# A change to a kernel

A Trainium2 kernel in raw Bass. Each change is traced through the code before it is run; then its result is given, and at the end why.

## The inputs

From the reference program:

~~~python
D_MODEL = 1024
BATCH = 1
SEQ = 512
DEPTH = 2
NORM_EPS = 1e-6
D_FF = 2816
D_MIX = D_MODEL
MLA_HEADS = 8
MLA_NOPE_DIM = 64
MLA_ROPE_DIM = 32
MLA_V_DIM = 64
MLA_QK_DIM = MLA_NOPE_DIM + MLA_ROPE_DIM
MLA_Q_RANK = 256
MLA_KV_RANK = 128
MLA_WIDTH = MLA_HEADS * MLA_V_DIM
ROPE_THETA = 10000.0
Q_BLOCK = 128
CONV_WIDTH = D_MIX // 4
CONV_KERNEL = 31
HY_WIDTH = D_MIX - MLA_WIDTH - CONV_WIDTH
HY_ORDER = 2
HY_SHORT_KERNEL = 3
HY_EMB_DIM = 33
HY_FILTER_DIM = 64
HY_FAST_DECAY_PCT = 0.3
HY_SLOW_DECAY_PCT = 1.5
HY_DECAY_TARGET = 1e-2
HY_FILTER_OUT = HY_ORDER * 2 * HY_WIDTH
IN_MLA_Q = MLA_Q_RANK
IN_MLA_KV = MLA_KV_RANK
IN_MLA_KPE = MLA_ROPE_DIM
IN_CONV = 2 * CONV_WIDTH
IN_HY = (HY_ORDER + 1) * HY_WIDTH
OFF_Q = 0
OFF_KV = OFF_Q + IN_MLA_Q
OFF_KPE = OFF_KV + IN_MLA_KV
OFF_CONV = OFF_KPE + IN_MLA_KPE
OFF_HY = OFF_CONV + IN_CONV
IN_COLS = OFF_HY + IN_HY
DEPTH_2 = 1
MEM_LEN = 256
HEAD_DIM = 64
NSA_HEADS = 16
NSA_KV_GROUPS = 4
CMP_LEN = 32
CMP_STRIDE = 16
def setup_inputs(seed=0):
    out = dict(first_inputs(seed))
    for name, value in second_inputs(seed + 1).items():
        if name != "x":
            out[name + "_2"] = value
    return out
def setup_inputs(seed=0):
    import zlib
    import numpy as np
    out = dict(_drawn_inputs(seed))
    spreads = {}
    factors = {'conv_ln_b': 2.895,
     'hy_filt_freq': 5.54,
     'g_mix_2': 3.128,
     'cmp_pos_k_2': 64.0,
     'cmp_pos_v_2': 64.0,
     'b_rg_a_2': 33.855,
     'b_rg_i_2': 8.0,
     'g_mem_2': 8.0,
     'g_mlp_2': 10.204,
     'g_final_2': 8.065,
     'conv_b_2': 3.632}
    for name, (base, spread) in spreads.items():
        noise = np.random.default_rng([zlib.crc32(name.encode()), seed]).standard_normal(out[name].shape)
        drawn = base * np.exp(spread * noise) if base else spread * noise
        out[name] = __import__('jax').numpy.asarray(drawn.astype(out[name].dtype))
    for name, factor in factors.items():
        out[name] = (out[name] * factor).astype(out[name].dtype)
    return out
~~~

## The kernel

This version passes the check below. Parts that the changes do not touch are left out, as marked.

~~~python
# ... lines 1 to 3 stand in the diff
import concourse.bass as bass
from concourse import mybir
F32 = mybir.dt.float32
F32R = mybir.dt.float32r
I32 = mybir.dt.int32
ALU = mybir.AluOpType
ACT = mybir.ActivationFunctionType
AX = mybir.AxisListType
P = 128
T = 512
TB = T // P
D = 1024
KC = D // P
# ... lines 17 to 21 left out
QK = NOPE + ROPE
# ... lines 23 to 25 left out
HYC = 256
HYF = 64
EMB = 33
MEM = 256
HEADS2, GROUPS = 16, 4
HD = 64
NCMP = (T - 32) // 16 + 1
# ... lines 33 to 38 stand in the diff
MAGIC = 1.5 * 2.0 ** 23
TWO_PI = (6.28125, 1.93500518798828125e-3, 3.0199159819567e-7)
NEG = -1e30
# ... lines 42 to 49 left out
    at, places = 0, {}
# ... lines 51 to 58 left out
def stream():
    first = {8: 0, 10: 0, 12: 0}
    out = []
    def add(k, n):
        out.append((k, first[k], n))
        first[k] += n
    def ffn(parts, per):
        for part in parts:
            add(8, per * part)
            add(part, 8)
    for _ in range(DEPTH):
        ffn(PARTS, 2)
        add(8, 14)
        add(8, 8)
# ... lines 73 to 81 stand in the diff
class Walk:
# ... lines 83 to 85 left out
    def gemm(self):
        self.n += 1
        self.m += 1
        return self.n - 1, self.m - 1
    def small(self):
        self.aux += 1
        self.m += 1
        return self.aux - 1, self.m - 1
# ... lines 94 to 98 left out
def build(nc, d):
    places, ncols = column_places()
    plan, _ = stream()
    ctx = ExitStack()
    with ctx:
# ... lines 104 to 106 left out
        K1 = 1024
        KB2 = T * 4
        X_AT, U_AT, RING_AT = 0, 16 * K1, 48 * K1
        H_AT = 96 * K1
        TMP_AT = 144 * K1
# ... lines 112 to 114 left out
        u_hi = place("u_hi", [P, KC, T], F32R, U_AT)
        u_lo = place("u_lo", [P, KC, T], F32R, U_AT + 16 * K1)
# ... lines 117 to 121 left out
        sq = [place(f"sq{i}", [P, T], F32, TMP_AT + i * KB2) for i in range(2)]
# ... lines 123 to 125 left out
        sg = [place(f"sg{i}", [P, T], F32, TMP_AT + (7 + i) * KB2) for i in range(2)]
        htmp = [place(f"htmp{i}", [P, T], F32, TMP_AT + (9 + i) * KB2) for i in range(2)]
        cosq = place("cosq", [P, T], F32, ROPE_AT)
        sinq = place("sinq", [P, T], F32, ROPE_AT + KB2)
        cols = place("cols", [P, ncols], F32, SMALL_AT)
        at = SMALL_AT + (ncols * 4 + 31) // 32 * 32
        ident = place("ident", [P, P], F32, at)
        ones = place("ones", [P, P], F32, at + 512)
        rot = place("rot", [P, P], F32, at + 1024)
        mx, nb, sums, e0, ri = (place(name, [P, 8, 8], F32, at + 1536 + 256 * k)
                                for k, name in enumerate(("mx", "nb", "sums", "e0", "ri")))
        assert at + 1536 + 5 * 256 <= 175 * K1
        R_AT = 175 * K1
        def mid(name, shape, at, dt=F32):
            return place(name, shape, dt, at)
# ... lines 141 to 173 left out
        pt = [mid(f"pt{i}", [P, 1, TB, P], U_AT + 2 * i * K1) for i in range(4)]
        y2 = mid("y2", [P, KC, T], R_AT)
        gm0 = mid("gm0", [P, KC, T], R_AT + 16 * K1)
# ... lines 177 to 181 left out
        rw = mid("rw", [P, T], H_AT + 29 * K1)
# ... lines 183 to 197 stand in the diff
        v2 = mid("v2", [P, 2, TB, 2, P], H_AT + 32 * K1)
        c_raw = mid("c_raw", [P, 4, T], H_AT + 40 * K1)
        w_c1 = mid("w_c1", [P, 16, 256], U_AT)
        c_dup = mid("c_dup", [P, GROUPS, T], U_AT + 16 * K1)
# ... lines 202 to 210 stand in the diff
        cmask = mid("cmask", [P, TB, CPAD], TMP_AT + 3 * KB2 + 768)
        causal = mid("causal", [P, P], TMP_AT + 3 * KB2 + 1280)
        cos_c = mid("cos_c", [HD, 2, GROUPS * NCMP], TMP_AT + 8 * KB2 + 768)
        out_t = mid("out_t", [P, KC, T], H_AT)
        psum = ctx.enter_context(nc.psum_tensor("psum", [P, 8 * T], F32))
        banks = [psum[:, T * i:T * i + T] for i in range(8)]
        ring = banks[0:4]
        score = [psum[:, T * i:T * i + 2 * T].rearrange("p (b n) -> p b n", b=2) for i in (4, 2)]
# ... lines 219 to 224 stand in the diff
        w_hi_ready = sem("w_hi_ready")
        w_split = sem("w_split")
        gemm_done = sem("gemm_done")
        aux_done = sem("aux_done")
        taken = [sem(f"taken{i}") for i in range(4)]
# ... lines 230 to 241 left out
        vec_ready = sem("vec_ready")
        act_ready = sem("act_ready")
        rope_done = sem("rope_done")
        s_full = sem("s_full")
        s_max = sem("s_max")
        exp_done = sem("exp_done")
        p_norm = sem("p_norm")
        t_full = sem("t_full")
        t_taken = sem("t_taken")
        pv_done = sem("pv_done")
        o_taken = sem("o_taken")
        consts_in = sem("consts_in")
        small_in = sem("small_in")
# ... lines 255 to 257 left out
        act_tick = sem("act_tick")
        out_written = sem("out_written")
        block = ctx.enter_context(nc.Block())
        def col(name, layer, k, rows=P):
            c = places[(name, layer) if layer is not None else name] + k
            return cols[0:rows, c:c + 1]
        def wait_taken(eng, m, i=None):
            eng.wait_ge(taken[m % 4], at_turn(m // 4 + 1, 1, i))
        def weights(n, k):
            hi = w_hi[n % SPLIT][:, 0:k * P].rearrange("p (k n) -> p k n", n=P)
            lo = w_lo[n % SPLIT][:, 0:k * P].rearrange("p (k n) -> p k n", n=P)
            return hi, lo
# ... lines 270 to 272 left out
        def unit(**kw):
            kw["rows"] = slice(0, P) if kw["kind"] == "cmp" else \
                slice(HD * (kw["head"] % 2), HD * (kw["head"] % 2) + HD)
            kw["closes"] = kw["kind"] == "cmp" or kw["head"] % 2 == 1 and kw["i"] == ORDER[-1]
            kw["opens"] = kw["kind"] == "cmp" or kw["head"] % 2 == 0 and kw["i"] == ORDER[0]
            kw["alone"] = kw["kind"] == "cmp"
            kw["chunks"] = [(t, 2 * CPAD) for t in range(TB)] if kw["kind"] == "cmp" else \
                [(c, P) for c in range(kw["n"] // P)]
            return kw
# ... lines 282 to 292 left out
        def nsa_units(compressed):
            out = []
# ... lines 295 to 301 stand in the diff
                                    gate=gates[:, :, 3 * hp:3 * hp + 6]
                                    .rearrange("p t (e k) -> p t e k", k=3)[:, :, :, 0]))
                    continue
                for i in ORDER:
                    n = P * (i + 1)
                    for h in (hp, hp + 1):
                        r = slice(HD * (h % 2), HD * (h % 2) + HD)
                        q = q2[r, h // 2, P * i:P * i + P]
                        out.append(unit(head=h, i=i, kind="pair", scale=HD ** -0.5, n=n, keep=prob2, pt=pt2,
                                        qk=[(b, q, k2[r, b, g, 0:n]) for b in range(2)],
                                        v=[[v2[:, b, j, g // 2, HD * (g % 2):HD * (g % 2) + HD]
                                            for j in range(i + 1)] for b in range(2)],
                                        gate=gates[:, i, 3 * h + 1:3 * h + 3]))
            return out
        def parts_of(units, s):
            return sum(len(u["v"]) for u in units[0:max(s, 0)])
# ... lines 318 to 377 left out
        def _(pe):
            w = Walk()
            def open_bank(m, i=None):
                if i is not None or m >= 4:
                    pe.wait_ge(taken[m % 4], at_turn(m // 4, 1, i))
                return ring[m % 4]
# ... lines 384 to 393 left out
            def of_u(ready=None):
                n, m = w.gemm()
                multiply(n, open_bank(m)[:, :], KC, lambda c: u_hi[:, c, :], lambda c: u_lo[:, c, :],
                         ready=ready)
# ... lines 398 to 442 left out
            def attention(units):
# ... lines 444 to 446 left out
                for s in range(len(units) + VALUES):
# ... lines 448 to 456 left out
                    if 0 <= s - TURN < len(units):
# ... lines 458 to 460 left out
                        for b in range(len(u["v"])):
                            pe.wait_ge(p_norm, p + b + 1)
# ... lines 463 to 474 stand in the diff
                        u, k = units[s - VALUES], u0 + s - VALUES
                        out = product[w.item % 2][u["rows"], :]
                        pe.wait_ge(t_taken, p0 + parts_of(units, s - VALUES + 1))
                        if w.item >= 2:
                            pe.wait_ge(o_taken, w.item - 1)
# ... lines 480 to 482 left out
                    elif s >= VALUES and (s - VALUES) % 2 == 1:
# ... lines 484 to 488 left out
                        for b in range(nb_):
                            for c in range(nc_):
                                last = b == nb_ - 1 and c == nc_ - 1
                                for u, k in both:
# ... lines 493 to 495 left out
                                    if last:
# ... lines 497 to 502 stand in the diff
            def rope_product(raw, rows, cols_, m_raw):
# ... lines 504 to 643 left out
                def project(j, i):
                    ready = u_arrives if i is None and j == 0 else None
                    multiply(w.n + j, open_bank(w.m + j, i)[:, :], KC, lambda c: u_hi[:, c, :],
                             lambda c: u_lo[:, c, :], i, ready, order=(4, 5, 6, 7, 0, 1, 2, 3))
# ... lines 648 to 666 left out
            for t in range(KC):
# ... lines 668 to 672 left out
                for k in range(2):
                    a, m = w.small()
                    pe.matmul(open_bank(m)[:, :], w_ra[:, k, t, :], xc[t % 2][:, :], start=True,
# ... lines 676 to 682 stand in the diff
            for k in range(2):
# ... lines 684 to 686 left out
            for k in range(2):
# ... lines 688 to 691 left out
                for tc in range(2):
                    for c in range(KC):
                        for q, (a_, b_) in enumerate(((mem_hi, hi), (mem_lo, hi), (mem_hi, lo))):
                            mm = pe.matmul(out[:, P * tc:P * tc + P], a_[:, c, P * tc:P * tc + P], b_[:, c, :],
                                           start=(c == 0 and q == 0), stop=(c == KC - 1 and q == 2),
                                           skip_group_check=True)
# ... lines 698 to 718 stand in the diff
                    rope_product(htmp[(k - 1) % 2][:, :], P, T, prev)
# ... lines 720 to 733 left out
            wait_taken(pe, src)
# ... lines 735 to 744 stand in the diff
                hid = []
# ... lines 746 to 764 left out
                else:
# ... lines 766 to 771 left out
                    mm.then_inc(aux_done, 1)
# ... lines 773 to 779 stand in the diff
                multiply(w.n + j, open_bank(w.m + j, i)[:, :], KC, lambda c: u_hi[:, c, :],
# ... lines 781 to 786 left out
        def _(act):
            w = Walk()
            def done(n, i=None):
                act.wait_ge(gemm_done, at_turn(n + 1, 4, i))
            def take(dst, src, m, func=ACT.Copy, **kw):
                return act.activation(dst, src, func, **kw).then_inc(taken[m % 4], 1)
            def small_load(dst, src):
                act.dma_start(dst, src).then_inc(small_in, 16)
                w.loads += 1
# ... lines 796 to 879 left out
            def attention(units):
                u0, p0 = w.unit, w.part
                for s in range(len(units) + TURN):
                    if s < len(units):
                        u, k = units[s], u0 + s
                        n, j = u["n"], k % 8
                        keep, sc = u["keep"][k % 4], score[s % 2]
                        act.wait_ge(s_max, k + 1)
# ... lines 888 to 901 stand in the diff
                    if s >= TURN:
                        u, k = units[s - TURN], u0 + s - TURN
                        p = p0 + parts_of(units, s - TURN)
                        if k >= 4:
                            act.wait_ge(pv_done, k - 3)
                        for b in range(len(u["v"])):
                            act.wait_ge(t_full, p + b + 1)
                            nch, rows = len(u["chunks"]), u["chunks"][0][1]
# ... lines 910 to 915 stand in the diff
            def small_done(a):
                act.wait_ge(aux_done, a + 1)
# ... lines 918 to 1065 left out
            for t in range(KC):
# ... lines 1067 to 1084 left out
                act.activation(th[:, :], rs[:, :], ACT.Tanh, scale=lamt[:, 7, t:t + 1]).then_inc(act_ready, 1)
# ... lines 1086 to 1101 stand in the diff
                take(kx[:, k, :], ring[m % 4][:, 0:MEM], m)
            for k in range(2):
                n, m = w.gemm()
# ... lines 1105 to 1125 stand in the diff
                        act.wait_ge(rope_done, w.rope)
# ... lines 1127 to 1139 left out
            take(sg[0][0:48, :], ring[m % 4][0:48, :], m, ACT.Sigmoid)
# ... lines 1141 to 1164 stand in the diff
                    small_done(a)
# ... lines 1166 to 1172 left out
                else:
                    for e in range(2):
# ... lines 1175 to 1177 left out
                        if e == 0:
                            act.activation(dst, src, ACT.Copy)
# ... lines 1180 to 1186 stand in the diff
            w.split += KC
# ... lines 1188 to 1193 left out
        def _(dve):
            w = Walk()
            links = [0]
            def step(ins):
                links[0] += 1
                ins.then_inc(dve_link, 1)
                return links[0]
            def link(ins):
                dve.wait_ge(dve_link, step(ins))
            def done(n, i=None):
                dve.wait_ge(gemm_done, at_turn(n + 1, 4, i))
            def small_done(a):
                dve.wait_ge(aux_done, a + 1)
            def arrived(ins):
                w.vec += 1
                return ins.then_inc(vec_ready, 1)
# ... lines 1210 to 1366 left out
            def rotate(raw, outs, cos, sin, rows, cols_, m_raw):
# ... lines 1368 to 1379 left out
                for k, (out, r0) in enumerate(outs):
# ... lines 1381 to 1384 left out
                    ins = dve.tensor_tensor(out, a_, b_, ALU.add)
# ... lines 1386 to 1388 left out
            def attention(units, take_tile):
                u0, p0, i0 = w.unit, w.part, w.item
                for s in range(len(units) + VALUES + 1):
                    if s < len(units):
# ... lines 1393 to 1395 left out
                        dve.wait_ge(s_full, k + 1)
                        if u["kind"] == "plain":
# ... lines 1398 to 1411 stand in the diff
                            mask = cmask[:, :, :].unsqueeze(2).broadcast_to([P, TB, 2, CPAD])
                            link(dve.tensor_tensor(each, each, mask, ALU.add))
                            link(dve.tensor_reduce(mx[:, j, :], rows_, AX.X, ALU.max))
# ... lines 1415 to 1421 stand in the diff
                    if 0 <= s - 1 < len(units):
# ... lines 1423 to 1425 left out
                        dve.wait_ge(exp_done, p0 + parts_of(units, s))
                        if u["kind"] == "plain":
# ... lines 1428 to 1443 stand in the diff
                            inv = ri[:, j, :].rearrange("p (t e) -> p t e", e=2)
                            link(dve.tensor_tensor(inv, inv, u["gate"], ALU.mult))
                            dve.tensor_tensor(rows_, rows_,
                                              ri[:, j, :].unsqueeze(2).broadcast_to([P, 2 * TB, CPAD]),
                                              ALU.mult).then_inc(p_norm, 1)
                    if s > VALUES and units[s - VALUES - 1]["closes"]:
                        dve.wait_ge(pv_done, u0 + s - VALUES)
                        if w.item:
# ... lines 1452 to 1457 stand in the diff
                def c(name, k, rows=P):
# ... lines 1459 to 1472 left out
                def convolve(count):
                    for tap in range(taps[0], taps[0] + count):
                        for t in range(2):
# ... lines 1476 to 1481 left out
                            else:
                                ins = dve.scalar_tensor_tensor(acc, src, c("conv_w", TAPS * t + tap), acc,
# ... lines 1484 to 1696 left out
            for t in range(KC):
# ... lines 1698 to 1713 left out
                link(dve.tensor_tensor_scan(rh[:, :], ra[:, :], isg[:, :], 0.0, ALU.mult, ALU.add))
# ... lines 1715 to 1722 stand in the diff
                 lows=[mem_lo[:, k, :] for k in range(KC)], highs=[mem_hi[:, k, :] for k in range(KC)], size=MEM)
# ... lines 1724 to 1744 stand in the diff
                    if item < 4:
# ... lines 1746 to 1750 left out
                prev = this
# ... lines 1752 to 1766 stand in the diff
# ... lines 1767 to 1775 left out
                if side == 0:
                    dve.wait_ge(small_in, 16 * w.loads)
                    flat = GROUPS * NCMP
                    rotate(htmp[0][0:HD, 0:flat],
# ... lines 1780 to 1790 stand in the diff
# ... lines 1791 to 1816 left out
    rot2 = np.zeros((P, P), f)
# ... lines 1818 to 1831 left out
    cc, sc = tables(np.arange(NCMP) * 16 + 31, HD)
    k["cos_c"] = np.stack([np.tile(cc, (1, GROUPS)), np.tile(sc, (1, GROUPS))], 1)
# ... lines 1834 to 1849 left out
    end = np.arange(NCMP) * 16 + 31
    cmask = np.full((T, CPAD), NEG)
# ... lines 1852 to 1859 left out
        gate, up, down = (a[f"{name}_w_{x}"][i] for x in ("gate", "up", "down"))
        first = 0
        for part in PARTS:
# ... lines 1863 to 1889 left out
    first = 0
    for part in PARTS2:
# ... lines 1892 to 1951 left out
~~~

## The check

Each version is built for the chip and then run in the instruction-level simulator with its race detector on. The run must end, and the outputs must be finite and agree with the reference within bounds. A version can fail by a data race, a semaphore race, a deadlock, NaN or inf, wrong values, a read of memory that it has not written, or a refusal by the build. The simulator fills memory that was never written with NaN and refuses most reads of bytes that still belong to an earlier tile.

## Change 1, to the kernel above

~~~diff
--- before.py
+++ after.py
@@ -1,3 +1,4 @@
+import itertools
 import math
 from contextlib import ExitStack
 import numpy as np
@@ -33,6 +34,10 @@
 CPAD = 32
 XHEADS = 4
 PARTS2 = (12, 12, 8)
+BLOCKS2 = (("gm2", 8), ("k", 4), ("q", 8), ("v", 4), ("g", 1), ("c", 4), ("gm0", 8))
+BESIDE = {4 * p + j: b for p in range(8) for j, b in enumerate(
+    ((("q", p + 1),) if p < 7 else (None,)) + (("gm0", p),) +
+    ((("gm2", 2 * p), ("gm2", 2 * p + 1)) if p < 4 else (("c", p - 4), None))) if b is not None}
 RING = 4
 SPLIT = 2
 SLOT = 12 * P
@@ -73,9 +78,13 @@
         ffn(PARTS, 2)
     add(8, 24)
     add(8, 6)
-    add(8, 8)
-    add(8, 21)
-    add(8, 8)
+    at = {}
+    for name, count in BLOCKS2:
+        at[name] = first[8]
+        first[8] += count
+    for name, i in [("k", i) for i in range(4)] + [("q", 0)] + [("v", i) for i in range(4)] + [("g", 0)] + \
+            [BESIDE[s] for s in sorted(BESIDE)]:
+        out.append((8, at[name] + i, 1))
     add(8, 8)
     ffn(PARTS2, 1)
     return out, first
@@ -183,15 +192,16 @@
         ra = mid("ra", [P, T], H_AT + 31 * K1)
         rh = mid("rh", [P, T], H_AT + 35 * K1)
         lamt = mid("lamt", [P, 8, KC], H_AT + 37 * K1)
-        mem_t = mid("mem_t", [P, KC, MEM], R_AT + 20 * K1)
+        mem_t = mid("mem_t", [P, KC, MEM], R_AT + 24 * K1)
         mem_hi = mid("mem_hi", [P, KC, MEM], H_AT + 8 * K1, F32R)
         mem_lo = mid("mem_lo", [P, KC, MEM], H_AT + 16 * K1, F32R)
         kx = mid("kx", [P, 2, MEM], H_AT + 24 * K1)
         vx = mid("vx", [P, 2, MEM], H_AT + 26 * K1)
         qx = mid("qx", [P, 2, T], H_AT + 28 * K1)
-        ox = mid("ox", [P, 2, T], H_AT + 32 * K1)
-        w_xo = mid("w_xo", [P, 2, D], H_AT + 36 * K1)
-        gm2 = [mid(f"gm2{i}", [P, T], H_AT + (44 + 2 * i) * K1) for i in range(2)]
+        ox = mid("ox", [P, 2, T], H_AT + 40 * K1)
+        w_xo = mid("w_xo", [P, 2, D], R_AT + 24 * K1)
+        gm2 = sg[1]
+        ptc = [mid(f"ptc{i}", [P, 1, TB, P], U_AT + 2 * i * K1) for i in range(4)]
         ptx = [mid(f"ptx{i}", [P, 1, TB, P], R_AT + (16 + 2 * i) * K1) for i in range(4)]
         q2 = mid("q2", [P, KC, T], H_AT)
         k2 = mid("k2", [P, 2, GROUPS, T], H_AT + 16 * K1)
@@ -202,9 +212,9 @@
         c_blk = mid("c_blk", [P, 16, GROUPS, NCMP], U_AT + 24 * K1)
         c_hid = mid("c_hid", [P, 2, GROUPS * NCMP], TMP_AT + 7 * KB2)
         w_c2 = mid("w_c2", [P, 2, HD], TMP_AT + 8 * KB2)
-        prob2 = [mid(f"prob2{i}", [P, 2, T], U_AT + 4 * i * K1) for i in range(4)]
-        pt2 = [mid(f"pt2{i}", [P, 2, TB, P], (H_AT + 40 * K1, U_AT + 16 * K1)[i // 2] + 4 * (i % 2) * K1)
-               for i in range(4)]
+        prob2 = [[mid(f"prob2{i}{b}", [P, T], RING_AT + (2 * i + b) * SLOT * 4 + KC * P * 4) for b in range(2)]
+                 for i in range(4)]
+        pt2 = [mid(f"pt2{i}", [P, 2, TB, P], TMP_AT + (4 + 2 * i) * KB2) for i in range(2)]
         k_cmp = mid("k_cmp", [P, GROUPS, 2, CPAD], TMP_AT + 10 * KB2)
         v_cmp = mid("v_cmp", [2 * CPAD, GROUPS, 2, HD], TMP_AT + 2 * KB2)
         gates = mid("gates", [P, TB, 48], TMP_AT + 3 * KB2)
@@ -219,6 +229,8 @@
         product = banks[0:2]
         turned = banks[6:8]
         gg, isg, th = (banks[4], banks[7]), banks[5], banks[6]
+        beside = (banks[0], banks[6])
+        pair_out, pair_turned = banks[1], banks[7]
         def sem(name):
             return ctx.enter_context(nc.semaphore(name))
         w_loaded = [sem(f"w_loaded{i}") for i in range(RING)]
@@ -295,7 +307,8 @@
             for hp in range(0, HEADS2, 2):
                 g = hp // (HEADS2 // GROUPS)
                 if compressed:
-                    out.append(unit(head=hp, i=None, kind="cmp", scale=HD ** -0.5, n=None, keep=prob2, pt=pt2,
+                    out.append(unit(head=hp, i=None, kind="cmp", scale=HD ** -0.5, n=None,
+                                    keep=[k_[0] for k_ in prob2], pt=ptc,
                                     qk=[(i, q2[:, hp // 2, P * i:P * i + P],
                                          k_cmp[:, g, :, :].rearrange("p e n -> p (e n)")) for i in range(TB)],
                                     v=[v_cmp[:, g, :, :].rearrange("p e c -> p (e c)")],
@@ -463,12 +476,7 @@
                             if p + b >= 2:
                                 pe.wait_ge(t_taken, p + b - 1)
                             for c, rows in u["chunks"]:
-                                if u["kind"] == "plain":
-                                    src = keep[:, P * c:P * c + P]
-                                elif u["kind"] == "pair":
-                                    src = keep[:, b, P * c:P * c + P]
-                                else:
-                                    src = keep[:, 0, rows * c:rows * c + rows]
+                                src = keep[:, rows * c:rows * c + rows]
                                 mm = pe.transpose(turned[(p + b) % 2][0:rows, P * c:P * c + P], src, ident[:, :])
                             mm.then_inc(t_full, 1)
                     if s >= VALUES and units[s - VALUES]["alone"]:
@@ -497,6 +505,98 @@
                                         mm.then_inc(pv_done, 1)
                         if both[1][0]["closes"]:
                             w.item += 1
+                w.unit += len(units)
+                w.part += parts_of(units, len(units))
+                pe.wait_ge(o_taken, w.item)
+            def pairs(units):
+                u0, p0 = w.unit, w.part
+                steps = len(units) // 2
+                for m in range(w.m - 4, w.m):
+                    wait_taken(pe, m)
+                def open_beside(m):
+                    wait_taken(pe, m - 2)
+                    return beside[m % 2]
+                raw = None
+                for s in range(steps + 2):
+                    now = [(units[2 * s + e], u0 + 2 * s + e) for e in range(2)] if s < steps else []
+                    last = [(units[2 * s - 2 + e], u0 + 2 * s - 2 + e) for e in range(2)] if 1 <= s <= steps else []
+                    if now:
+                        pe.wait_ge(exp_done, p0 + parts_of(units, 2 * s))
+                        for b in range(2):
+                            for e, (u, _) in enumerate(now):
+                                mm = pe.matmul(score[e][:, b, 0:u["n"]], u["qk"][b][1], u["qk"][b][2], start=True,
+                                               stop=True, skip_group_check=True)
+                                if b == 1:
+                                    mm.then_inc(s_full, 1)
+                    chunks = iter(())
+                    m_now = None
+                    if s in BESIDE:
+                        n, m_now = w.gemm()
+                        bank = open_beside(m_now)
+                        pe.wait_ge(w_split, n + 1)
+                        hi, lo = weights(n, KC)
+                        chunks = iter(range(KC))
+                    def project(count):
+                        for c in itertools.islice(chunks, count):
+                            pe.matmul(bank[:, :], hi[:, c, :], u_hi[:, c, :], start=(c == 0), stop=False,
+                                      skip_group_check=True)
+                            pe.matmul(bank[:, :], hi[:, c, :], u_lo[:, c, :], start=False, stop=False,
+                                      skip_group_check=True)
+                            mm = pe.matmul(bank[:, :], lo[:, c, :], u_hi[:, c, :], start=False, stop=(c == KC - 1),
+                                           skip_group_check=True)
+                            if c == KC - 1:
+                                mm.then_inc(gemm_done, 1)
+                    def turn_part(e, b):
+                        u, k = last[e]
+                        p = p0 + parts_of(units, 2 * s - 2 + e) + b
+                        pe.wait_ge(p_norm, p + 1)
+                        pe.wait_ge(t_taken, p)
+                        for c, rows in u["chunks"]:
+                            mm = pe.transpose(pair_turned[:, P * c:P * c + P], u["keep"][k % 4][b][:, P * c:P * c + P],
+                                              ident[:, :])
+                        mm.then_inc(t_full, 1)
+                    project(2)
+                    if last:
+                        turn_part(0, 0)
+                    project(2)
+                    if last:
+                        turn_part(0, 1)
+                    project(1)
+                    if raw is not None:
+                        kind, t, m_raw = raw
+                        a, m = w.small()
+                        out = open_beside(m)
+                        if kind == "q":
+                            wait_taken(pe, m_raw)
+                            mm = pe.matmul(out[:, :], rot[:, :], htmp[t % 2][:, :], start=True, stop=True)
+                        else:
+                            for c in range(2):
+                                mm = pe.matmul(out[:, :], w_xo[:, c, P * t:P * t + P], ox[:, c, :], start=(c == 0),
+                                               stop=(c == 1))
+                        mm.then_inc(aux_done, 1)
+                    if last:
+                        turn_part(1, 0)
+                    project(2)
+                    if last:
+                        turn_part(1, 1)
+                    project(1)
+                    if last:
+                        pe.wait_ge(t_taken, p0 + parts_of(units, 2 * s))
+                        if last[0][0]["opens"]:
+                            pe.wait_ge(o_taken, w.item)
+                        tiles = last[0][0]["i"] + 1
+                        for b in range(2):
+                            for c in range(tiles):
+                                end = b == 1 and c == tiles - 1
+                                for u, k in last:
+                                    mm = pe.matmul(pair_out[u["rows"], P * u["i"]:P * u["i"] + P], u["v"][b][c],
+                                                   u["pt"][k % 2][:, b, c, :], start=(b == 0 and c == 0), stop=end,
+                                                   skip_group_check=True)
+                                    if end:
+                                        mm.then_inc(pv_done, 1)
+                        if last[1][0]["closes"]:
+                            w.item += 1
+                    raw = (*BESIDE[s], m_now) if s in BESIDE and BESIDE[s][0] in ("q", "gm2") else None
                 w.unit += len(units)
                 w.part += parts_of(units, len(units))
                 pe.wait_ge(o_taken, w.item)
@@ -676,7 +776,7 @@
                               stop=True).then_inc(aux_done, 1)
             w.act += 2 * KC
             w.vec += KC
-            w.loads += 1
+            w.loads += 5
             for k in range(2):
                 of_u()
             norm(KC, size=MEM)
@@ -698,21 +798,10 @@
                 mm.then_inc(gemm_done, 1)
             attention(cross_units())
             pe.wait_ge(small_in, 16 * w.loads)
-            for t in range(KC):
-                of_u()
-                a, m = w.small()
-                out = open_bank(m)
-                for c in range(2):
-                    mm = pe.matmul(out[:, :], w_xo[:, c, P * t:P * t + P], ox[:, c, :], start=(c == 0),
-                                   stop=(c == 1))
-                mm.then_inc(aux_done, 1)
-            w.vec += KC
-            w.loads += 3
-            pe.wait_ge(small_in, 16 * w.loads)
             prev = None
-            for k in range(13):
+            for k in range(6):
                 this = None
-                if k < 12:
+                if k < 5:
                     of_u()
                     this = w.m - 1
                 if prev is not None:
@@ -735,10 +824,9 @@
             for t in range(TB):
                 mm = pe.transpose(out[:, 48 * t:48 * t + 48], sg[0][0:48, P * t:P * t + P], ident[0:48, 0:48])
             mm.then_inc(aux_done, 1)
-            for k in range(4 + KC):
-                of_u()
+            pairs(nsa_units(False))
             for side in range(2):
-                w.loads += 5 if side == 0 else 2
+                w.loads += 4 if side == 0 else 2
                 pe.wait_ge(small_in, 16 * w.loads)
                 w.vec += 1
                 pe.wait_ge(vec_ready, w.vec)
@@ -773,7 +861,6 @@
                     wait_taken(pe, m)
             pe.wait_ge(rope_done, w.rope)
             attention(nsa_units(True))
-            attention(nsa_units(False))
             w.split += KC
             def project2(j, i):
                 ready = u_arrives if i is None and j == 0 else None
@@ -888,14 +975,8 @@
                         if s >= 4:
                             act.wait_ge(t_full, p0 + parts_of(units, s - 3))
                         if u["kind"] == "cmp":
-                            flat = keep[:, 0, 0:2 * TB * CPAD]
+                            flat = keep[:, 0:2 * TB * CPAD]
                             act.activation(flat, flat, ACT.Exp, scale=u["scale"]).then_inc(exp_done, 1)
-                        elif u["kind"] == "pair":
-                            act.activation(e0[:, j, 0:1], nb[:, j, 1:2], ACT.Exp).then_inc(act_tick, 1)
-                            for b in range(2):
-                                act.activation(keep[:, b, 0:n], sc[:, b, 0:n], ACT.Exp, bias=nb[:, j, b:b + 1],
-                                               scale=u["scale"], accum_out=sums[:, j, b:b + 1])\
-                                   .then_inc(exp_done, 1)
                         else:
                             act.activation(keep[:, 0:n], sc[:, 0, 0:n], ACT.Exp, bias=nb[:, j, 0:1],
                                            scale=u["scale"], accum_out=sums[:, j, 0:1]).then_inc(exp_done, 1)
@@ -910,6 +991,70 @@
                             act.activation(u["pt"][k % 4][0:rows, b, 0:nch, :],
                                            turned[(p + b) % 2][0:rows, 0:P * nch]
                                            .rearrange("p (c q) -> p c q", q=P), ACT.Copy).then_inc(t_taken, 1)
+                w.unit += len(units)
+                w.part += parts_of(units, len(units))
+                w.item += sum(u["closes"] for u in units)
+            def pairs(units):
+                u0, p0 = w.unit, w.part
+                steps = len(units) // 2
+                raw = None
+                m_out = None
+                for s in range(steps + 2):
+                    if s in BESIDE:
+                        fresh = w.gemm()
+                    if raw is not None:
+                        kind, t, n, m = raw
+                        src = beside[m % 2]
+                        done(n)
+                        if kind == "q":
+                            if t >= 2:
+                                act.wait_ge(rope_done, w.rope - 1)
+                            take(htmp[t % 2][:, :], src[:, :], m)
+                        elif kind == "gm2":
+                            if m_out is not None:
+                                wait_taken(act, m_out)
+                            take(gm2[:, :], src[:, :], m, ACT.Tanh, scale=0.5)
+                        elif kind == "gm0":
+                            take(gm0[:, t, :], src[:, :], m, ACT.Tanh, scale=0.5)
+                        else:
+                            take(c_raw[:, t, :], src[:, :], m)
+                        if kind in ("q", "gm2"):
+                            m_extra = w.small()[1]
+                            if kind == "q":
+                                w.rope += 1
+                            else:
+                                m_out = m_extra
+                    if s > max(BESIDE) + 1 and s == steps:
+                        small_load(w_c1[:, :, :], d["w_c1"][0])
+                        small_load(w_c2[:, :, :], d["w_c2"][0])
+                        small_load(cos_c[:, :, :], d["cos_c"])
+                        small_load(cmask[:, :, :], d["cmask"])
+                    for e in range(2):
+                        if 1 <= s <= steps:
+                            i = 2 * s - 2 + e
+                            u, k = units[i], u0 + i
+                            p = p0 + parts_of(units, i)
+                            if s >= 2:
+                                act.wait_ge(pv_done, u0 + 2 * s - 2)
+                            for b in range(2):
+                                act.wait_ge(t_full, p + b + 1)
+                                nch = len(u["chunks"])
+                                act.activation(u["pt"][k % 2][:, b, 0:nch, :],
+                                               pair_turned[:, 0:P * nch].rearrange("p (c q) -> p c q", q=P),
+                                               ACT.Copy).then_inc(t_taken, 1)
+                        if s < steps:
+                            u, k = units[2 * s + e], u0 + 2 * s + e
+                            j, n_ = k % 8, u["n"]
+                            keep, sc = u["keep"][k % 4], score[e]
+                            act.wait_ge(s_max, k + 1)
+                            if s >= 2:
+                                act.wait_ge(t_full, p0 + parts_of(units, 2 * s - 2))
+                            act.activation(e0[:, j, 0:1], nb[:, j, 1:2], ACT.Exp).then_inc(act_tick, 1)
+                            for b in range(2):
+                                act.activation(keep[b][:, 0:n_], sc[:, b, 0:n_], ACT.Exp, bias=nb[:, j, b:b + 1],
+                                               scale=u["scale"], accum_out=sums[:, j, b:b + 1])\
+                                   .then_inc(exp_done, 1)
+                    raw = (*BESIDE[s], *fresh) if s in BESIDE else None
                 w.unit += len(units)
                 w.part += parts_of(units, len(units))
                 w.item += sum(u["closes"] for u in units)
@@ -1086,16 +1231,21 @@
                 act.wait_ge(act_ready, w.act + 1)
                 act.activation(sqt[:, :], th[:, :], ACT.Sqrt).then_inc(act_ready, 1)
                 w.act += 2
+                if t == 2:
+                    small_load(rot[:, :], d["rot2"])
+                    small_load(cosq[:, :], d["cos2"])
+                    small_load(sinq[:, :], d["sin2"])
             w.vec += KC
             act.wait_ge(vec_ready, w.vec)
             act.wait_ge(small_in, 16 * w.loads)
-            small_load(w_xo[:, :, :], d["w_xo"])
             for k in range(2):
                 n, m = w.gemm()
                 done(n)
                 take(qx[:, k, :], ring[m % 4][:, :], m)
             norm([mem_t[:, c, :] for c in range(KC)], D, lambda c: None, [mem_hi[:, c, :] for c in range(KC)],
                  size=MEM)
+            small_load(w_xo[:, :, :], d["w_xo"])
+            small_load(causal[:, :], d["causal"])
             for k in range(2):
                 n, m = w.gemm()
                 done(n)
@@ -1105,21 +1255,9 @@
                 done(n)
                 take(vx[:, :, P * k:P * k + P], ring[m % 4][:, 0:MEM].rearrange("p (t c) -> p t c", c=P), m)
             attention(cross_units())
-            for t in range(KC):
-                n, m = w.gemm()
-                done(n)
-                if t >= 2:
-                    act.wait_ge(vec_ready, w.vec + t - 1)
-                take(gm2[t % 2][:, :], ring[m % 4][:, :], m, ACT.Sigmoid)
-                w.small()
-            w.vec += KC
-            small_load(rot[:, :], d["rot2"])
-            small_load(cosq[:, :], d["cos2"])
-            small_load(sinq[:, :], d["sin2"])
-            act.wait_ge(vec_ready, w.vec)
-            act.wait_ge(small_in, 16 * w.loads)
-            for k in range(13):
-                if k < 12:
+            act.wait_ge(o_taken, w.item)
+            for k in range(6):
+                if k < 5:
                     n, m = w.gemm()
                     done(n)
                     if k >= 2:
@@ -1141,24 +1279,12 @@
             a, m = w.small()
             small_done(a)
             take(gates[:, :, :], ring[m % 4][:, 0:48 * TB].rearrange("p (t c) -> p t c", c=48), m)
-            for k in range(4):
-                n, m = w.gemm()
-                done(n)
-                take(c_raw[:, k, :], ring[m % 4][:, :], m)
-            for k in range(KC):
-                n, m = w.gemm()
-                done(n)
-                take(gm0[:, k, :], ring[m % 4][:, :], m, ACT.Sigmoid)
+            pairs(nsa_units(False))
             for side in range(2):
                 if side == 1:
                     act.wait_ge(rope_done, w.rope)
-                small_load(w_c1[:, :, :], d["w_c1"][side])
-                small_load(w_c2[:, :, :], d["w_c2"][side])
-                if side == 0:
-                    act.dma_start(cos_c[:, :, :], d["cos_c"]).then_inc(small_in, 16)
-                    act.dma_start(cmask[:, :, :], d["cmask"]).then_inc(small_in, 16)
-                    act.dma_start(causal[:, :], d["causal"]).then_inc(small_in, 16)
-                    w.loads += 3
+                    small_load(w_c1[:, :, :], d["w_c1"][1])
+                    small_load(w_c2[:, :, :], d["w_c2"][1])
                 w.vec += 1
                 for mh in range(2):
                     a, m = w.small()
@@ -1180,7 +1306,6 @@
                         else:
                             take(dst, src, m)
             attention(nsa_units(True))
-            attention(nsa_units(False))
             act.wait_ge(o_taken, w.item)
             for c in range(KC):
                 act.activation(u_hi[:, c, :], y2[:, c, :], ACT.Copy).then_inc(u_hi_ready, 1)
@@ -1398,14 +1523,6 @@
                             link(dve.tensor_reduce(mx[:, j, 0:1], sc[:, 0, 0:n], AX.X, ALU.max))
                             dve.tensor_scalar(nb[:, j, 0:1], mx[:, j, 0:1], -u["scale"], None, ALU.mult)\
                                .then_inc(s_max, 1)
-                        elif u["kind"] == "pair":
-                            edge = sc[:, :, n - P:n]
-                            link(dve.tensor_tensor(edge, edge, causal[:, :].unsqueeze(1).broadcast_to([P, 2, P]),
-                                                   ALU.add))
-                            link(dve.tensor_reduce(mx[:, j, 0:2], sc[:, :, 0:n], AX.X, ALU.max))
-                            step(dve.tensor_scalar(nb[:, j, 0:1], mx[:, j, 0:1], -u["scale"], None, ALU.mult))
-                            dve.tensor_scalar(nb[:, j, 1:2], mx[:, j, 1:2], col("padfloor", None, u["i"]),
-                                              -u["scale"], ALU.max, ALU.mult).then_inc(s_max, 1)
                         else:
                             rows_ = sc[:, 0, 0:2 * TB * CPAD].rearrange("p (t n) -> p t n", n=CPAD)
                             each = sc[:, 0, 0:2 * TB * CPAD].rearrange("p (t e n) -> p t e n", e=2, n=CPAD)
@@ -1415,7 +1532,7 @@
                             link(dve.tensor_scalar(mx[:, j, :], mx[:, j, :], FLOOR, None, ALU.max))
                             if s >= 4:
                                 dve.wait_ge(t_full, p0 + parts_of(units, s - 3))
-                            dve.tensor_tensor(u["keep"][k % 4][:, 0, 0:2 * TB * CPAD]
+                            dve.tensor_tensor(u["keep"][k % 4][:, 0:2 * TB * CPAD]
                                               .rearrange("p (t n) -> p t n", n=CPAD), rows_,
                                               mx[:, j, :].unsqueeze(2).broadcast_to([P, 2 * TB, CPAD]),
                                               ALU.subtract).then_inc(s_max, 1)
@@ -1428,16 +1545,8 @@
                             link(dve.reciprocal(ri[:, j, 0:1], sums[:, j, 0:1]))
                             dve.tensor_scalar(keep[:, 0:n], keep[:, 0:n], ri[:, j, 0:1], None, ALU.mult)\
                                .then_inc(p_norm, 1)
-                        elif u["kind"] == "pair":
-                            link(dve.scalar_tensor_tensor(sums[:, j, 1:2], e0[:, j, 0:1],
-                                                          col("npad", None, u["i"]), sums[:, j, 1:2],
-                                                          ALU.mult, ALU.add))
-                            link(dve.reciprocal(ri[:, j, 0:2], sums[:, j, 0:2]))
-                            for b in range(2):
-                                dve.tensor_scalar(keep[:, b, 0:n], keep[:, b, 0:n], ri[:, j, b:b + 1],
-                                                  u["gate"][:, b:b + 1], ALU.mult, ALU.mult).then_inc(p_norm, 1)
                         else:
-                            rows_ = keep[:, 0, 0:2 * TB * CPAD].rearrange("p (t n) -> p t n", n=CPAD)
+                            rows_ = keep[:, 0:2 * TB * CPAD].rearrange("p (t n) -> p t n", n=CPAD)
                             link(dve.tensor_reduce(sums[:, j, :], rows_, AX.X, ALU.add))
                             link(dve.tensor_scalar(sums[:, j, :], sums[:, j, :], 1e-30, None, ALU.max))
                             link(dve.reciprocal(ri[:, j, :], sums[:, j, :]))
@@ -1452,6 +1561,61 @@
                             dve.wait_ge(o_taken, w.item)
                         take_tile(w.item - i0, product[w.item % 2][:, :]).then_inc(o_taken, 1)
                         w.item += 1
+                w.unit += len(units)
+                w.part += parts_of(units, len(units))
+            def pairs(units, take_tile):
+                u0, p0, i0 = w.unit, w.part, w.item
+                steps = len(units) // 2
+                raw = None
+                for s in range(steps + 2):
+                    if s in BESIDE:
+                        m_now = w.gemm()[1]
+                    for e in range(2 if s < steps else 0):
+                        u, k = units[2 * s + e], u0 + 2 * s + e
+                        j, n = k % 8, u["n"]
+                        sc = score[e]
+                        edge = sc[:, :, n - P:n]
+                        dve.wait_ge(s_full, k + 1)
+                        link(dve.tensor_tensor(edge, edge, causal[:, :].unsqueeze(1).broadcast_to([P, 2, P]), ALU.add))
+                        link(dve.tensor_reduce(mx[:, j, 0:2], sc[:, :, 0:n], AX.X, ALU.max))
+                        step(dve.tensor_scalar(nb[:, j, 0:1], mx[:, j, 0:1], -u["scale"], None, ALU.mult))
+                        dve.tensor_scalar(nb[:, j, 1:2], mx[:, j, 1:2], col("padfloor", None, u["i"]),
+                                          -u["scale"], ALU.max, ALU.mult).then_inc(s_max, 1)
+                    if s >= 2 and units[2 * s - 3]["closes"]:
+                        dve.wait_ge(pv_done, u0 + 2 * s - 2)
+                        take_tile(w.item - i0, pair_out[:, :]).then_inc(o_taken, 1)
+                        w.item += 1
+                    if raw is not None:
+                        kind, t, m_raw = raw
+                        a, m = w.small()
+                        out = beside[m % 2][:, :]
+                        wait_taken(dve, m_raw)
+                        if kind == "q":
+                            step(dve.tensor_tensor(sq[0][:, :], htmp[t % 2][:, :], cosq[:, :], ALU.mult))
+                            dve.wait_ge(aux_done, a + 1)
+                            link(dve.tensor_tensor(out, out, sinq[:, :], ALU.mult))
+                            dve.tensor_tensor(q2[:, t, :], out, sq[0][:, :], ALU.add).then_inc(taken[m % 4], 1)
+                            wait_taken(dve, m)
+                            dve.sem_inc(rope_done, 1)
+                            w.rope += 1
+                        else:
+                            dve.wait_ge(aux_done, a + 1)
+                            link(dve.scalar_tensor_tensor(out, gm2[:, :], 1.0, out, ALU.add, ALU.mult))
+                            dve.scalar_tensor_tensor(y2[:, t, :], out, 0.5, y2[:, t, :], ALU.mult,
+                                                     ALU.add).then_inc(taken[m % 4], 1)
+                            wait_taken(dve, m)
+                    for e in range(2 if s < steps else 0):
+                        u, k = units[2 * s + e], u0 + 2 * s + e
+                        j, n = k % 8, u["n"]
+                        dve.wait_ge(exp_done, p0 + parts_of(units, 2 * s + e + 1))
+                        link(dve.scalar_tensor_tensor(sums[:, j, 1:2], e0[:, j, 0:1], col("npad", None, u["i"]),
+                                                      sums[:, j, 1:2], ALU.mult, ALU.add))
+                        link(dve.reciprocal(ri[:, j, 0:2], sums[:, j, 0:2]))
+                        for b in range(2):
+                            keep = u["keep"][k % 4][b][:, 0:n]
+                            dve.tensor_scalar(keep, keep, ri[:, j, b:b + 1], u["gate"][:, b:b + 1], ALU.mult,
+                                              ALU.mult).then_inc(p_norm, 1)
+                    raw = (*BESIDE[s], m_now) if s in BESIDE and BESIDE[s][0] in ("q", "gm2") else None
                 w.unit += len(units)
                 w.part += parts_of(units, len(units))
             def mixer(layer):
@@ -1715,8 +1879,9 @@
                 arrived(dve.tensor_tensor(y2[:, t, :], rh[:, :], g[:, :], ALU.mult))
                 w.act += 2
             w.n, w.m, w.aux = n0 + 3 * KC, m0 + 5 * KC, w.aux + 2 * KC
+            w.loads += 3
             dve.wait_ge(small_in, 16 * w.loads)
-            w.loads += 1
+            w.loads += 2
             w.n += 2
             w.m += 2
             norm([mem_t[:, k, :] for k in range(KC)], lambda k: col("g_mem", None, k),
@@ -1724,21 +1889,11 @@
             w.n += 4
             w.m += 4
             attention(cross_units(), lambda tile, src: dve.tensor_copy(ox[:, tile, :], src))
-            for t in range(KC):
-                _, m_g = w.gemm()
-                a, m = w.small()
-                wait_taken(dve, m_g)
-                small_done(a)
-                dve.tensor_tensor(sq[t % 2][:, :], ring[m % 4][:, :], gm2[t % 2][:, :], ALU.mult)\
-                   .then_inc(taken[m % 4], 1)
-                wait_taken(dve, m)
-                arrived(dve.tensor_tensor(y2[:, t, :], y2[:, t, :], sq[t % 2][:, :], ALU.add))
-            w.loads += 3
             dve.wait_ge(small_in, 16 * w.loads)
             prev = None
-            for k in range(13):
+            for k in range(6):
                 this = None
-                if k < 12:
+                if k < 5:
                     this = w.gemm()[1]
                 if prev is not None:
                     item = k - 1
@@ -1752,15 +1907,16 @@
             for k in range(5):
                 w.gemm()
                 w.small()
-            w.n += 4 + KC
-            w.m += 4 + KC
-            gathered = w.m - KC - 1
+            def merge(tile, src):
+                link(dve.scalar_tensor_tensor(src, gm0[:, tile, :], 1.0, src, ALU.add, ALU.mult))
+                return dve.scalar_tensor_tensor(y2[:, tile, :], src, 0.5, y2[:, tile, :], ALU.mult, ALU.add)
+            pairs(nsa_units(False), merge)
             wait_taken(dve, w.m - 1)
             dve.wait_ge(rope_done, w.rope)
             step(dve.memset(k_cmp[:, :, :, :], 0.0))
             step(dve.memset(v_cmp[:, :, :, :], 0.0))
             for side in range(2):
-                w.loads += 5 if side == 0 else 2
+                w.loads += 4 if side == 0 else 2
                 for g in range(GROUPS):
                     src = c_raw[HD * (g % 2):HD * (g % 2) + HD, 2 * side + g // 2, :]
                     step(dve.tensor_copy(c_dup[0:HD, g, :], src))
@@ -1780,11 +1936,7 @@
                            [(k_cmp[HD * half:HD * half + HD, :, half, 0:NCMP], 0)
                             for half in range(2)], cos_c[:, 0, :], cos_c[:, 1, :], HD, flat, m_raw)
             wait_taken(dve, m_raw)
-            def merge(tile, src):
-                link(dve.tensor_tensor(sq[0][:, :], src, gm0[:, tile, :], ALU.mult))
-                return dve.tensor_tensor(y2[:, tile, :], y2[:, tile, :], sq[0][:, :], ALU.add)
             attention(nsa_units(True), merge)
-            attention(nsa_units(False), merge)
             dve.wait_ge(o_taken, w.item)
             for c in range(KC):
                 dve.wait_ge(u_hi_ready, w.split + 1)
~~~

### Trace

1. Hunks in order.
- `itertools` is imported. `BLOCKS2` and `BESIDE` are added, and `stream` orders 37 eight-chunk blocks by them.
- `mem_t`, `ox`, `w_xo`, `gm2`, `prob2` and `pt2` move, and `ptc` is new.
- `beside` is banks 0 and 6, `pair_out` bank 1, `pair_turned` bank 7.
- cmp units use `k_[0]` and `ptc`.
- PE: transposes simplified, `pairs` added, `w.loads` 5 and 4, the gm2 loop removed, rope loop 13 to 6.
- ACT: pair branch removed, `pairs` added, small loads moved, sigmoid becomes tanh(x/2).
- DVE: the same, with `merge` working in PSUM.

2. Weight stream. The old counts were 8+21+8 = 37. `BLOCKS2` sums 8+4+8+4+1+4+8 = 37, in the old host order. The emitted list has 4 k, q0, 4 v, g, then `BESIDE`: 7 q, 8 gm0, 8 gm2, 4 c = 27. The total is 10+27 = 37. Compute issues 5 rope gemms, 5 more, then one per `s in BESIDE`, in the same order. The indices agree.

3. `prob2` inside the weight ring. A slot is 12·128·4 = 6144 B. Each buffer starts at 4096 in its slot and takes 2048 B, so it ends exactly at 6144. Eight slots fill 48K to 96K. Do weights write there? `weights(n, k)` touches 0:k·P, and around `pairs` every block has k=8, or 4096 B. Twelve-chunk blocks return only after 8 project blocks and the first up blocks, beyond a ring of 4. The bytes are disjoint.

4. H and R regions. `ox` is H+40K to 44K, under `c_raw`. Its last read is the gm2 small for t=7, on PE step 16. The first c gemm is step 18, taken at ACT step 19. `w_xo` is R+24K to 32K, under `gm0` tiles 4 to 7. Tile 4 is a gemm at step 17, taken at step 18, after the read at step 16. ACT reaches it through `done(n)` of a later PE gemm. `v2` (H+32K to 40K) no longer meets `ox`. `mem_t` shares `w_xo`'s bytes, and the load is issued after ACT's `norm`. The norm body and the users of R+28K to 32K are left out. With separate `lows` and `highs`, nothing printed shows a later read of `mem_t`.

5. TMP region. `pt2` takes slots 4 to 7 (4096 B each for two). `sg[0]` in slot 7 was read by PE's gate transposes, before ACT's first `t_full`. `gm2` is slot 8, last read at DVE step 16. `w_c2` and `cos_c` arrive there at ACT step 32. Gates 768 B, cmask to 1280, causal to 1792: all inside slot 3. Causal is loaded before cross attention. What else occupies slot 3 is left out, though cross rows are only MEM·4 = 1024 B wide, below 1280.

6. PSUM. Scores use banks 4,5 and 2,3; the rest are 0, 6, 1 and 7, so nothing overlaps. At entry PE waits for four taken values. `open_beside(m)` waits for m-2, the last user of that parity. Take q at step 0 as M: step 1 has gm0 as M+1 and the rotation as M+2, which waits for M. At step 2, M+3 waits for M+1. Within a step gemm and small take consecutive numbers, so they always lie in different banks. PE, ACT and DVE each call `gemm` and then `small`, so the numbers match.

7. Accumulation in bank 1. Two heads interleave with `start` at b=0, c=0. The PSUM page says a first matmul clears bits over the bank on the quadrants written. The heads write partitions 0-63 and 64-127, so neither clears the other's bits. A new i clears bits for columns already complete, but leaves their data. That is harmless.

8. Step counts by hand.
- s=0: PE writes scores and two `s_full`; DVE gives two `s_max`; ACT gives four `exp_done`.
- s=1: PE waits `exp_done` 4 and issues scores, then four transposes through bank 7, each after `t_taken` p. ACT copies unit 0, exponentiates unit 2, copies unit 1, exponentiates unit 3.
- s=16, middle: ACT takes gm2 t=7 after `wait_taken(act, m_out)`, which DVE gave at step 15. PE then opens the small, whose m-2 is that same `m_out`, the small of gm2 t=6. DVE waits `aux_done`, whose two preceding transposes need only ACT's e=0 copies. No circle forms.
- s=32: only transposes and PV of units 62 and 63. s=33: DVE waits `pv_done` 64 and takes tile 7.

9. Buffer reuse. Is `pt2[k % 2]` overwritten early? Unit 2s-2+e replaces 2s-4+e, and ACT waits `pv_done` of 2s-2 units, which covers it. `keep[k % 4]` at step s replaces step s-2, and `t_full` through `parts_of(units, 2*s-2)` covers that. Bank 1 reopens only after `o_taken` reaches `w.item`, and DVE's take for a close at s-2 is in step s ahead of the values PE then needs.

10. q2 readiness. PE reads tile p+1 at step 4p+4 before any `open_beside`. DVE wrote it in step 4p+1 and passed `wait_taken(dve, m)` before later `s_max`. PE's `exp_done` wait for step 4p+3 depends on those, so the write is ordered. For `htmp`, t=2 waits `rope_done` w.rope-1, which is q0's rotation, the last user of `htmp[0]`. t=1 has no wait, but `done(n)` follows PE's ring waits past item 3.

11. PE's `pairs` never adds to `w.rope`, while DVE adds 7. Does the later `pe.wait_ge(rope_done, w.rope)` become too weak for `k_cmp`? If `rope_product` is what counts, it passes early. However, side 1's `pe.wait_ge(vec_ready, w.vec)` comes after DVE's side 0 rotation in DVE order, and `wait_taken(pe, m)` precedes the attention. The writes are ordered anyway, and the threshold stays reachable.

12. Loads and removed waits. Three at t==2, plus `w_xo` and causal, make 5 on PE. DVE adds 3, waits, adds 2, waits after cross attention. ACT waits for the first group before issuing the next. The last group is 4, issued at s=32, after `done` of the step 30 gemm at s=31, so `w_c1` over `u_hi` is safe. The KC counts of `w.vec` go from all three engines.

13. Arithmetic. sigmoid(x) = 0.5(1+tanh(x/2)). DVE computes (g+1)·src, then 0.5·src+y2, with one PSUM tensor input per instruction as the PSUM page requires. gm2 reaches y2[t] before tile t's merge: t=0 at DVE step 3 against 5, t=1 at 4 against 9. The cmp merge follows a wait on `o_taken`. `ptc` lies over `w_c1`, whose last read precedes `t_full`.

14. Weighing. No printed line yields a fault. The riskiest new access is `gm0` tile 4 over `w_xo`, closed by gm0 tile 4 being one gemm later than the last w_xo product and by `done(n)`. What remains is the unseen occupants around the moved `mem_t` and the earlier loads of causal and the rope tables. If one of these fails, it would be a data race. The forecast is a pass.

Verdict before the run: it passes the check (chance of passing: 77 in 100).

### Result

The version failed with a data race.

~~~text
RaceCondition: Single-core race (core 0)
READ(q2_150) without proper synchronization with prior op WRITE(q2_150) which is DVE instruction #1610, but this READ is only synchronized with DVE instructions through #1609.
Prior Instruction I-21692 : DVE TensorTensor wait:S[taken2]>=124 out=[dt.float32@q2_150_set:[[4096, 128], [1, 512]]] in=[dt.float32@sq0_62_set:[[512, 128], [1, 512]], dt.float32@sq1_63_set:[[512, 128], [1, 512]]] op=AluOpType.add  update:S[rope_done]++1
Current Instruction I-11636 :  PE Matmult wait:S[exp_done]>=80 out=[dt.float32@psum_set+2048:[[4096, 128], [1, 128]]] in=[dt.float32@k2_151_set:[[4096, 64], [1, 128]], dt.float32@q2_150_set:[[4096, 64], [1, 128]]] start_tensor_calc=True stop_tensor_calc=True tile_size=(64, 128) tile_position=(0, 0) 
~~~

## Trying a fix

The prior write is the `DVE` instruction #1610, a `TensorTensor` add of `sq0` and `sq1` into a full tile of `q2` that adds to `rope_done`: the rotation of q0, the fifth and last item of the shortened loop. The reader is the PE score matmul behind `exp_done` >= 80, that is `pe.wait_ge(exp_done, p0 + parts_of(units, 2 * s))` at s = 0. That wait counts only earlier units, and PE is ordered only through #1609. The write itself waits on `taken2`, so the bank release comes before it and cannot cover it. Change 1 set this off by putting `pairs(nsa_units(False))` ahead of PE's `rope_done` wait. Step 10 covered tiles p+1 only. PE has to wait for five rotations beyond the count before the loop. The same omission leaves PE's count without the seven rotations in `pairs`, so it is set there too.

~~~diff
--- before.py
+++ after.py
@@ -799,4 +799,5 @@
             attention(cross_units())
             pe.wait_ge(small_in, 16 * w.loads)
+            roped = w.rope + 5
             prev = None
             for k in range(6):
@@ -825,5 +826,7 @@
                 mm = pe.transpose(out[:, 48 * t:48 * t + 48], sg[0][0:48, P * t:P * t + P], ident[0:48, 0:48])
             mm.then_inc(aux_done, 1)
+            pe.wait_ge(rope_done, roped)
             pairs(nsa_units(False))
+            w.rope = roped + 7
             for side in range(2):
                 w.loads += 4 if side == 0 else 2
~~~

The fifth increment of `rope_done` sits on the `q2` write, so PE's first score matmul now follows it, and the first reuse of `htmp[1]` gains the same cover. `DVE` reaches that increment without anything from `pairs`, so no circle arises. The new risk is the count: it assumes that PE's `w.rope` is exact before the loop. Five plus seven matches the rotations that `DVE` makes. Moved tiles whose old occupants are left out could still show a second race. Chance of passing: 72 in 100.

The patched version passed the check.

The pass confirms that the missing order was that of q0's rotation, and that the counts are reachable; the patched version was not run on a chip. The patch cures the fault with one wait ahead of `pairs`. It holds back PE's first step until that rotation ends and keeps every part of the change. `w.rope = roped + 7` was not run alone, so its need is unproven: step 11 finds the later reads ordered without it.

## Why change 1 failed

The deciding rule is in the Trainium skill's overview: the engines run in parallel and are ordered only by semaphores. A wait covers a write only where the increment it counts comes with that write or after it.

Before the change, the pair attention followed `pe.wait_ge(rope_done, w.rope)` and `attention(nsa_units(True))`, which protected its first read of `q2`.

The missing order is real on a chip. In PE's order four v gemms and the gate gemm lie between q0's rotation product and the read, and no wait orders the write on `DVE` before that read, so stale data there is possible but unlikely (not run).

The trace in hindsight. Step 10 went wrong. It asks whether `q2` is ready only for "tile p+1", the tiles rotated inside `pairs`, and closes with "so the write is ordered". Tile 0, written by `rotate` before `pairs`, was never asked about.

Step 8 wrote "s=0: PE writes scores" without listing the waits in front. At s=0 `parts_of(units, 0)` is 0, so the `exp_done` wait says nothing about the rotation of q0, and the `taken` waits concern PSUM banks.

Step 11 came closest. It quotes `pe.wait_ge(rope_done, w.rope)` and notes that PE does not count the new rotations, but looks only at `k_cmp` afterwards. The diff shows that wait standing after `pairs(nsa_units(False))`, with `attention(nsa_units(False))` removed from behind it. That was enough to see that the first read of `q2` had lost its guard.

Step 14's "No printed line yields a fault" is therefore false. It then placed the remaining risk on `mem_t`, causal and the rope tables, which the message does not concern; the patched version passed with all of them left as they were.

To carry over. When a block of work is moved ahead of a semaphore wait that used to precede it, list for its first trip every operand's last writer and the exact increment that covers that write. A bank-release count raised one instruction before the final SBUF write does not cover it.
